# Expert hidden-state buffers doubled by chunk parity, the last hidden transpose and next-block gather copies moved, and constant and small-parameter loads moved between DMA queues

A Trainium2 kernel in raw Bass, reviewed for correctness before it was run.

## The reference

~~~python
import math
import jax, jax.numpy as jnp
from jax import lax
import numpy as np
D_MODEL = 1024
BATCH = 1
SEQ = 256
DEPTH = 2
HEAD_DIM = 64
SB_HEADS = 8
DIFF_HEADS = 4
SB_WIDTH = SB_HEADS * HEAD_DIM
DIFF_QK_WIDTH = DIFF_HEADS * 2 * HEAD_DIM
DIFF_VDIM = 2 * HEAD_DIM
DIFF_WIDTH = DIFF_HEADS * DIFF_VDIM
MIX_WIDTH = SB_WIDTH + DIFF_WIDTH
QKV_WIDTH = 3 * SB_WIDTH + 2 * DIFF_QK_WIDTH + DIFF_WIDTH
SPLITS = [SB_WIDTH, 2 * SB_WIDTH, 3 * SB_WIDTH,
          3 * SB_WIDTH + DIFF_QK_WIDTH, 3 * SB_WIDTH + 2 * DIFF_QK_WIDTH]
Q_BLOCK = 128
N_BUCKETS = 32
MAX_DISTANCE = 128
D_FF_DENSE = 2816
N_EXPERTS = 8
TOP_K = 2
D_FF_EXPERT = 3584
MOE_BLOCK = 128
N_DENSE = (DEPTH + 1) // 2
N_MOE = DEPTH // 2
NORM_EPS = 1e-6
kernel_name = "hybrid_stickbreak_diffattn_moe"
def rms_norm(x, g):
    xf = x.astype(jnp.float32)
    y = xf * lax.rsqrt(jnp.mean(xf * xf, axis=-1, keepdims=True) + NORM_EPS)
    return (y * g.astype(jnp.float32)).astype(x.dtype)
def t5_causal_bucket(n):
    max_exact = N_BUCKETS // 2
    nf = jnp.maximum(n, 1).astype(jnp.float32)
    large = max_exact + (jnp.log(nf / max_exact) / math.log(MAX_DISTANCE / max_exact)
                         * (N_BUCKETS - max_exact)).astype(jnp.int32)
    large = jnp.minimum(large, N_BUCKETS - 1)
    return jnp.where(n < max_exact, n, large)
def stick_breaking_attention(q, k, v):
    S = q.shape[1]
    scale = HEAD_DIM ** -0.5
    outs = []
    for blk in range(S // Q_BLOCK):
        q0 = blk * Q_BLOCK
        kl = q0 + Q_BLOCK
        z = jnp.einsum('bqhd,bkhd->bhqk', q[:, q0:kl], k[:, :kl]).astype(jnp.float32) * scale
        t_pos = q0 + jnp.arange(Q_BLOCK)[:, None]
        s_pos = jnp.arange(kl)[None, :]
        mask = s_pos < t_pos
        log_stay = jnp.where(mask, jax.nn.log_sigmoid(-z), 0.0)
        between = lax.cumsum(log_stay, axis=3, reverse=True) - log_stay
        a = jnp.where(mask, jnp.exp(jax.nn.log_sigmoid(z) + between), 0.0)
        outs.append(jnp.einsum('bhqk,bkhd->bqhd', a.astype(v.dtype), v[:, :kl]))
    return jnp.concatenate(outs, axis=1)
def differential_attention(q, k, v, bias_by_dist, lam):
    S = q.shape[1]
    scale = HEAD_DIM ** -0.5
    outs = []
    for blk in range(S // Q_BLOCK):
        q0 = blk * Q_BLOCK
        kl = q0 + Q_BLOCK
        z = jnp.einsum('bqhcd,bkhcd->bhcqk', q[:, q0:kl], k[:, :kl]).astype(jnp.float32) * scale
        dist = (q0 + jnp.arange(Q_BLOCK)[:, None]) - jnp.arange(kl)[None, :]
        bias = jnp.take(bias_by_dist, jnp.maximum(dist, 0), axis=0)
        z = z + jnp.transpose(bias, (2, 0, 1))[None, :, None]
        z = jnp.where(dist >= 0, z, -jnp.inf)
        p = jax.nn.softmax(z, axis=-1)
        w = p[:, :, 0] - lam * p[:, :, 1]
        outs.append(jnp.einsum('bhqk,bkhe->bqhe', w.astype(v.dtype), v[:, :kl]))
    return jnp.concatenate(outs, axis=1)
def swiglu(h, w_gate, w_up, w_down):
    return (jax.nn.silu(h @ w_gate) * (h @ w_up)) @ w_down
def moe_swiglu(h, router_w, w_gate, w_up, w_down):
    B, S, D = h.shape
    n = B * S
    xf = h.reshape(n, D)
    logits = jnp.dot(xf.astype(jnp.float32), router_w.astype(jnp.float32))
    top_logit, top_idx = lax.top_k(logits, TOP_K)
    gates = jax.nn.softmax(top_logit, axis=-1)
    n_assign = n * TOP_K
    expert_ids = top_idx.reshape(-1)
    token_ids = jnp.arange(n_assign, dtype=jnp.int32) // TOP_K
    order = jnp.argsort(expert_ids)
    sorted_exp = expert_ids[order]
    sorted_tok = token_ids[order]
    sorted_gate = gates.reshape(-1)[order]
    counts = jnp.bincount(expert_ids, length=N_EXPERTS)
    starts = jnp.cumsum(counts) - counts
    padded = (counts + MOE_BLOCK - 1) // MOE_BLOCK * MOE_BLOCK
    pad_ends = jnp.cumsum(padded)
    pad_starts = pad_ends - padded
    dest = pad_starts[sorted_exp] + (jnp.arange(n_assign, dtype=jnp.int32) - starts[sorted_exp])
    n_blocks = -(-n_assign // MOE_BLOCK) + N_EXPERTS
    cap = n_blocks * MOE_BLOCK
    buf = jnp.zeros((cap, D), xf.dtype).at[dest].set(xf[sorted_tok])
    block_exp = jnp.minimum(
        jnp.searchsorted(pad_ends, jnp.arange(n_blocks, dtype=jnp.int32) * MOE_BLOCK, side='right'),
        N_EXPERTS - 1)
    def expert_block(args):
        xb, e = args
        return swiglu(xb, w_gate[e], w_up[e], w_down[e])
    yb = lax.map(expert_block, (buf.reshape(n_blocks, MOE_BLOCK, D), block_exp))
    y = yb.reshape(cap, D)[dest] * sorted_gate[:, None].astype(xf.dtype)
    out = jax.ops.segment_sum(y, sorted_tok, num_segments=n)
    return out.reshape(B, S, D)
def setup_inputs(seed: int = 0) -> dict:
    key = jax.random.key(seed)
    ks = jax.random.split(key, 24)
    f32 = jnp.float32
    nrm = lambda k, shape, s: jax.random.normal(k, shape, f32) * s
    gain = lambda k, shape: 1.0 + 0.02 * jax.random.normal(k, shape, f32)
    return {
        "x": jax.random.normal(ks[0], (BATCH, SEQ, D_MODEL), f32),
        "w_in": nrm(ks[1], (DEPTH, D_MODEL, QKV_WIDTH), D_MODEL ** -0.5),
        "w_out": nrm(ks[2], (DEPTH, MIX_WIDTH, D_MODEL), MIX_WIDTH ** -0.5),
        "attn_norm": gain(ks[3], (DEPTH, D_MODEL)),
        "ffn_norm": gain(ks[4], (DEPTH, D_MODEL)),
        "sb_out_norm": gain(ks[5], (DEPTH, HEAD_DIM)),
        "diff_subln": gain(ks[6], (DEPTH, DIFF_VDIM)),
        "lambda_q1": nrm(ks[7], (DEPTH, HEAD_DIM), 0.1),
        "lambda_k1": nrm(ks[8], (DEPTH, HEAD_DIM), 0.1),
        "lambda_q2": nrm(ks[9], (DEPTH, HEAD_DIM), 0.1),
        "lambda_k2": nrm(ks[10], (DEPTH, HEAD_DIM), 0.1),
        "rel_bias": nrm(ks[11], (N_BUCKETS, DIFF_HEADS), 0.5),
        "dense_w_gate": nrm(ks[12], (N_DENSE, D_MODEL, D_FF_DENSE), D_MODEL ** -0.5),
        "dense_w_up": nrm(ks[13], (N_DENSE, D_MODEL, D_FF_DENSE), D_MODEL ** -0.5),
        "dense_w_down": nrm(ks[14], (N_DENSE, D_FF_DENSE, D_MODEL), D_FF_DENSE ** -0.5),
        "router_w": nrm(ks[15], (N_MOE, D_MODEL, N_EXPERTS), D_MODEL ** -0.5),
        "expert_w_gate": nrm(ks[16], (N_MOE, N_EXPERTS, D_MODEL, D_FF_EXPERT), D_MODEL ** -0.5),
        "expert_w_up": nrm(ks[17], (N_MOE, N_EXPERTS, D_MODEL, D_FF_EXPERT), D_MODEL ** -0.5),
        "expert_w_down": nrm(ks[18], (N_MOE, N_EXPERTS, D_FF_EXPERT, D_MODEL), D_FF_EXPERT ** -0.5),
        "final_norm": gain(ks[19], (D_MODEL,)),
    }
def reference(x, w_in, w_out, attn_norm, ffn_norm, sb_out_norm, diff_subln,
              lambda_q1, lambda_k1, lambda_q2, lambda_k2, rel_bias,
              dense_w_gate, dense_w_up, dense_w_down, router_w,
              expert_w_gate, expert_w_up, expert_w_down, final_norm):
    B, S, _ = x.shape
    bias_by_dist = rel_bias.astype(jnp.float32)[t5_causal_bucket(jnp.arange(S, dtype=jnp.int32))]
    for i in range(DEPTH):
        h = rms_norm(x, attn_norm[i])
        proj = jnp.einsum('bsd,de->bse', h, w_in[i])
        sb_q, sb_k, sb_v, df_q, df_k, df_v = jnp.split(proj, SPLITS, axis=-1)
        sb = stick_breaking_attention(sb_q.reshape(B, S, SB_HEADS, HEAD_DIM),
                                      sb_k.reshape(B, S, SB_HEADS, HEAD_DIM),
                                      sb_v.reshape(B, S, SB_HEADS, HEAD_DIM))
        sb = rms_norm(sb, sb_out_norm[i]).reshape(B, S, SB_WIDTH)
        lambda_init = 0.8 - 0.6 * math.exp(-0.3 * i)
        lam = (jnp.exp(jnp.sum(lambda_q1[i].astype(jnp.float32) * lambda_k1[i].astype(jnp.float32)))
               - jnp.exp(jnp.sum(lambda_q2[i].astype(jnp.float32) * lambda_k2[i].astype(jnp.float32)))
               + lambda_init)
        df = differential_attention(df_q.reshape(B, S, DIFF_HEADS, 2, HEAD_DIM),
                                    df_k.reshape(B, S, DIFF_HEADS, 2, HEAD_DIM),
                                    df_v.reshape(B, S, DIFF_HEADS, DIFF_VDIM),
                                    bias_by_dist, lam)
        df = (rms_norm(df, diff_subln[i]) * (1.0 - lambda_init)).reshape(B, S, DIFF_WIDTH)
        x = x + jnp.einsum('bse,ed->bsd', jnp.concatenate([sb, df], axis=-1), w_out[i])
        h2 = rms_norm(x, ffn_norm[i])
        if i % 2 == 0:
            j = i // 2
            x = x + swiglu(h2, dense_w_gate[j], dense_w_up[j], dense_w_down[j])
        else:
            j = i // 2
            x = x + moe_swiglu(h2, router_w[j], expert_w_gate[j], expert_w_up[j], expert_w_down[j])
    return rms_norm(x, final_norm)
_drawn_inputs = setup_inputs
def setup_inputs(seed=0):
    import zlib
    import numpy as np
    out = dict(_drawn_inputs(seed))
    spreads = {}
    factors = {'lambda_q2': 3.016, 'final_norm': 2.843}
    for name, (base, spread) in spreads.items():
        noise = np.random.default_rng([zlib.crc32(name.encode()), seed]).standard_normal(out[name].shape)
        drawn = base * np.exp(spread * noise) if base else spread * noise
        out[name] = __import__('jax').numpy.asarray(drawn.astype(out[name].dtype))
    for name, factor in factors.items():
        out[name] = (out[name] * factor).astype(out[name].dtype)
    return out
~~~

## The kernel before

This version passed the check below.

Parts that the change does not touch are left out, as marked.

~~~python
from contextlib import ExitStack
import math
import numpy as np
import concourse.bass as bass
from concourse import mybir
F32 = mybir.dt.float32
F32R = mybir.dt.float32r
BF16 = mybir.dt.bfloat16
I32 = mybir.dt.int32
ALU = mybir.AluOpType
ACT = mybir.ActivationFunctionType
AX = mybir.AxisListType
P = 128
D = 1024
S = 256
TT = S // P
KT = D // P
DEPTH = 2
SB_HEADS, DF_HEADS, HD = 8, 4, 64
HALF = SB_HEADS * HD
QKV = 6 * HALF
FD = 2816
FE = 3584
NE = 8
EPS = 1e-6
CH = 512
N_BUCKETS, MAX_DISTANCE = 32, 128
MASKED = -1.0e30
PIECE = 2048
RAW = 7
SPL = 3
D_FULL = FD // CH
D_REST = FD - D_FULL * CH
FT = FD // P
E_CH = FE // CH
PROJ = 12
WOUT = 4
DENSE_GU = 4 * D_FULL + 2
DENSE_DN = FD * D // (P * PIECE)
LAYER1 = PROJ + WOUT + DENSE_GU + DENSE_DN
MOE0 = LAYER1 + PROJ + WOUT
PER_BLOCK = 6 * E_CH
MAX_BLOCKS = S * 2 // P + NE - 1
TAB = MAX_BLOCKS + 1
NOT_CHOSEN = 1000.0
PAIRS = SB_HEADS // 2
ZW = 3 * P
STEPS = DF_HEADS * TT
SIGN = -2 ** 31
C_ID, C_NTRI, C_NONE, C_TRIS, C_ONE, C_IOTA = (P * i for i in range(6))
C_REV = 6 * P
C_E = C_REV + NE
C_LE = C_E + NE
C_B = C_LE + NE * NE
C_OH = C_B + TAB
C_MASKED = C_OH + 384
C_FLIP = C_MASKED + DF_HEADS
C_END = C_FLIP + P
CONSTS = C_OH
# ... lines 60 to 87 left out
def build(nc, x, w_in, w_out, attn_norm, ffn_norm, sb_out_norm, diff_subln, lambda_q1, lambda_k1,
          lambda_q2, lambda_k2, rel_bias, dense_w_gate, dense_w_up, dense_w_down, router_w,
          expert_w_gate, expert_w_up, expert_w_down, final_norm, consts, out):
    with ExitStack() as ctx:
        def sb(name, shape, dt=F32, stack=ctx):
            return stack.enter_context(nc.sbuf_tensor(name, shape, dt))
        def sem(name):
            return ctx.enter_context(nc.semaphore(name))
# ... lines 96 to 111 left out
        ps = ctx.enter_context(nc.psum_tensor("ps", [P, 8, 512], F32))
# ... lines 113 to 115 left out
        with ExitStack() as phase:
# ... lines 117 to 134 left out
            with ExitStack() as early:
# ... lines 136 to 140 left out
                bkt = sb("bkt", [N_BUCKETS + 1, 384 + DF_HEADS], F32, early)
                vrow = sb("vrow", [DF_HEADS, 384], F32, early)
                flip = sb("flip", [P, P], F32, early)
            att = sp_("att", [P, 2, 2, ZW])
            wd = sp_("wd", [P, 2, S])
        with ExitStack() as phase:
            hT_hi = sb("hT_hi", [P, FT, S], F32R, phase)
            hT_lo = sb("hT_lo", [P, FT, S], F32R, phase)
        until_experts.close()
        with ExitStack() as phase:
            def se(name, shape, dt=F32):
                return sb(name, shape, dt, phase)
            xe_hi = se("xe_hi", [P, KT, P], F32R)
            xe_lo = se("xe_lo", [P, KT, P], F32R)
            rows3 = se("rows3", [P, 3, TT, D], BF16)
            onehot = se("onehot", [P, TT, P], BF16)
            hot32 = se("hot32", [P, TT, P])
            onehotT = se("onehotT", [P, TT, P], F32R)
            he_hi = se("he_hi", [P, 4, P], F32R)
            he_lo = se("he_lo", [P, 4, P], F32R)
            ye_hi = se("ye_hi", [P, D], F32R)
            ye_lo = se("ye_lo", [P, D], F32R)
            sil = se("sil", [P, 2, CH])
            hid = se("hid", [P, 2, CH])
            rT = se("rT", [P, KT, S])
            rw = se("rw", [P, KT, NE])
            lgT = se("lgT", [NE, S])
            lg = se("lg", [P, TT, NE])
            lg2 = se("lg2", [P, TT, NE])
            m1 = se("m1", [P, TT])
            m2 = se("m2", [P, TT])
            eq1, rk1, oh1 = se("eq1", [P, TT, NE]), se("rk1", [P, TT, NE]), se("oh1", [P, TT, NE])
# ... lines 173 to 193 left out
            gate = se("gate", [P, TT, TAB])
            ebi = se("ebi", [P, TAB], I32)
            nbi = se("nbi", [P, 1], I32)
        scratch = nc.dram_tensor("bias_scratch", (DF_HEADS, 384), F32, kind="Internal").ap()
        ident = cst[:, C_ID:C_ID + P]
        neg_tri = cst[:, C_NTRI:C_NTRI + P]
        neg_one = cst[:, C_NONE:C_NONE + P]
        iota = cst[:, C_IOTA:C_IOTA + P]
        raw_in = [sem(f"raw_in{i}") for i in range(RAW)]
        hi_ready, lo_ready, piece_used = sem("hi_ready"), sem("lo_ready"), sem("piece_used")
        x_in = [sem("x_in0"), sem("x_in1")]
        cst_in, small_in, lam_ld, bkt_in = (sem(n) for n in ("cst_in", "small_in", "lam_ld", "bkt_in"))
        rw_in = sem("rw_in")
        gain_first, gain_in = sem("gain_first"), sem("gain_in")
        x_done, tile0_done = [sem("x_done0"), sem("x_done1")], sem("tile0_done")
        eps_done, row_rstd_done = sem("eps_done"), sem("row_rstd_done")
        row_ss_done = sem("row_ss_done")
        ss_done, head_sums, head_rstd_done, sb_rows = (sem(n) for n in ("ss_done", "head_sums", "head_rstd_done", "sb_rows"))
        rows_done = [sem("rows_done0"), sem("rows_done1")]
        t_done, t_hi, t_lo = sem("t_done"), sem("t_hi"), sem("t_lo")
        proj_saved, proj_saved2 = sem("proj_saved"), sem("proj_saved2")
        z_done, absz_done, ln_done, sp_done, spm_done, tri_done, a_done, am_done, pv_done = (
            sem(n) for n in ("z_done", "absz_done", "ln_done", "sp_done", "spm_done", "tri_done", "a_done", "am_done", "pv_done"))
        z0_done, zd0_done, v_df_saved = sem("z0_done"), sem("zd0_done"), sem("v_df_saved")
        sbo_saved = sem("sbo_saved")
# ... lines 219 to 267 left out
        ORDER = expert_pieces()
        assert len(ORDER) == PER_BLOCK and PER_BLOCK % RAW == 0 and PER_BLOCK % SPL == 0
        AT = {k: i for i, k in enumerate(ORDER)}
        ROUNDS = PER_BLOCK // RAW
# ... lines 272 to 280 left out
        def split_lo(dve, n, b=None):
            dve.wait_ge(hi_ready, nth(n + 1, b))
            nc.vector.tensor_tensor(w_lo[:, n % SPL, :], raw[:, n % RAW, :],
                                    w_hi[:, n % SPL, :].bitcast(F32), ALU.subtract).then_inc(lo_ready, 1)
        block = ctx.enter_context(nc.Block())
        @block.sync
        def _(sp):
            for t in range(TT):
                sp.dma_start(xs[:, t, :], x[0, t * P:t * P + P, :]).then_inc(x_in[t], 16)
            def load(n, src, b=None):
                if n >= RAW:
                    sp.wait_ge(lo_ready, nth(n - RAW + 1, b))
                dst = raw[:, n % RAW, :].rearrange("p (k n) -> p k n", n=src.shape[-1])
                sp.dma_start(dst, src).then_inc(raw_in[n % RAW], 16)
            for n, src in enumerate(sources):
                load(n, src)
            def load_block(b, e):
                for i, (kind, c, h) in enumerate(ORDER):
                    if kind == "down":
                        src = edown_v[e, :, 4 * c + 2 * h:4 * c + 2 * h + 2, :]
                    else:
                        src = (egate_v if kind == "gate" else eup_v)[e, :, 4 * h:4 * h + 4, c * CH:c * CH + CH]
                    load(MOE0 + i, src.rearrange("e p k n -> (e p) k n"), b)
            load_block(0, slice(0, 1))
            sp.wait_ge(tab_done, 1)
            final = sp.value_load(nbi[0:1, 0:1], min_val=3, max_val=MAX_BLOCKS - 1)
            with sp.Fori(1, final + 1) as b:
                load_block(b, bass.ds(sp.value_load(ebi[0:1, bass.ds(b, 1)], min_val=0, max_val=NE - 1), 1))
            for t in range(TT):
                sp.wait_ge(out_rows, t + 1)
                sp.dma_start(out[0, t * P:t * P + P, :], hn[:, t, :]).then_inc(out_sent, 16)
            sp.wait_ge(out_sent, 16 * TT)
        @block.gpsimd
        def _(pool):
            norms = [attn_norm[0], ffn_norm[0], attn_norm[1], ffn_norm[1], final_norm]
            def load_gain(m):
                pool.wait_ge(rows_done[1], [None, 1, 3, 4, 6][m])
                pool.dma_start(gain[:], norms[m].partition_broadcast(P)).then_inc(gain_in, 16)
            pool.dma_start(bkt[:, 0:384], consts[0:N_BUCKETS + 1, C_OH:C_OH + 384]).then_inc(bkt_in, 16)
            pool.dma_start(bkt[0:N_BUCKETS, 384:384 + DF_HEADS], rel_bias[:, :]).then_inc(bkt_in, 16)
            pool.dma_start(bkt[N_BUCKETS:N_BUCKETS + 1, 384:384 + DF_HEADS],
                           consts[N_BUCKETS:N_BUCKETS + 1, C_MASKED:C_FLIP]).then_inc(bkt_in, 16)
            pool.dma_start(flip[:], consts[:, C_FLIP:C_END]).then_inc(bkt_in, 16)
            for i, v in enumerate((lambda_q1, lambda_q2, lambda_k1, lambda_k2)):
                pool.dma_start(lam_in[:, i], v.rearrange("l d -> (l d)").partition_broadcast(P)).then_inc(lam_ld, 16)
            pool.dma_start(g_sb[:].rearrange("p l d -> p (l d)"),
                           sb_out_norm.rearrange("l d -> (l d)").partition_broadcast(P)).then_inc(small_in, 16)
            pool.dma_start(g_df[:].rearrange("p l d -> p (l d)"),
                           diff_subln.rearrange("l d -> (l d)").partition_broadcast(P)).then_inc(small_in, 16)
            pool.wait_ge(vrow_done, 1)
            pool.dma_start(scratch, vrow[:]).then_inc(scratch_done, 16)
            pool.wait_ge(scratch_done, 16)
            pool.dma_start(bias_up, bass.AP(scratch.tensor, 0, [[1, P], [384, DF_HEADS], [1, S]])).then_inc(bias_in, 16)
            def causal(tile, parity):
                for h in range(2):
                    v = tile[:, parity, h].rearrange("p (a q) -> p a q", q=P)[:, 0:3:2, :]
                    last = nc.gpsimd.affine_select(out=v, in_=v, compare_op=ALU.is_gt, fill=0.0, base=0,
                                                   pattern=[[0, 2], [1, P]], channel_multiplier=-1)
                return last
            for l in range(DEPTH):
                for g in range(PAIRS):
                    i = PAIRS * l + g
                    pool.wait_ge(sp_done, i + 1)
                    causal(spl, g % 2).then_inc(spm_done, 1)
                    pool.wait_ge(a_done, i + 1)
                    causal(att, g % 2).then_inc(am_done, 1)
                    if g == 0 and l == 0:
                        load_gain(1)
                pool.wait_ge(sbo_saved, l + 1)
                pool.wait_ge(small_in, 16 * 2)
                for t in range(TT):
                    h = hn[:, t, 0:HALF].rearrange("p (h d) -> p h d", d=HD)
                    nc.gpsimd.tensor_tensor(h, h, g_sb[:, l, :].unsqueeze(1).to_broadcast([P, SB_HEADS, HD]),
                                            ALU.mult).then_inc(sb_rows, 1)
                if l == 0:
                    load_gain(2)
                    load_gain(3)
            pool.wait_ge(piece_used, MOE0)
            pool.dma_start(rw[:], router_w[0].rearrange("(k p) e -> p k e", p=P)).then_inc(rw_in, 16)
            for t in range(TT):
                pool.wait_ge(rows_done[t], 6)
                nc.gpsimd.tensor_copy(rows3[:, 0, t], hn[:, t]).then_inc(part_done, 1)
            pool.wait_ge(part_done, TT + 1)
            nc.gpsimd.tensor_tensor(rows3[:, 2], hn[:], rows3[:, 1], ALU.subtract).then_inc(rest_done, 1)
            load_gain(4)
        @block.tensor
        def _(pe):
            def mm3(o, s_hi, s_lo, m_hi, m_lo, start, stop):
                pe.matmul(o, s_hi, m_hi, start=start, stop=False, skip_group_check=True)
                pe.matmul(o, s_hi, m_lo, start=False, stop=False, skip_group_check=True)
                return pe.matmul(o, s_lo, m_hi, start=False, stop=stop, skip_group_check=True)
            def piece(n, b=None):
                pe.wait_ge(lo_ready, nth(n + 1, b))
                return w_hi[:, n % SPL, :], w_lo[:, n % SPL, :]
            def columns_out(n, bank, half, k_tiles=4, width=CH):
                hi, lo = piece(n)
                for ct in range(width // P):
# ... lines 378 to 384 left out
            def rows_out(n, bank, half, ends=False):
                hi, lo = piece(n)
                for t in range(TT):
                    for k in range(4):
                        kk = 4 * half + k
                        last = mm3(ps[:, bank + t, :], aT_hi[:, kk, t * P:t * P + P], aT_lo[:, kk, t * P:t * P + P],
                                   hi[:, k * CH:k * CH + CH], lo[:, k * CH:k * CH + CH],
                                   start=(kk == 0), stop=(kk == KT - 1))
                    if ends and t == 0:
                        last.then_inc(tile0_done, 1)
                last.then_inc(piece_used, 1)
            def turn_rows(r, banks=range(4)):
                for t in range(TT):
                    if len(banks) == 4:
                        pe.wait_ge(rows_done[t], r + 1)
                    for j in banks:
                        for q in range(2):
                            last = pe.transpose(ps[:, 4 + j, (2 * q + t) * P:(2 * q + t) * P + P],
                                                hn[:, t, (2 * j + q) * P:(2 * j + q) * P + P], ident)
                        if t == TT - 1:
                            last.then_inc(t_done, 1)
            pe.wait_ge(cst_in, 16)
            for l in range(DEPTH):
                n0 = LAYER1 * l
                turn_rows(3 * l)
                def project(u, bank):
                    for half in range(2):
                        if u == 0:
                            pe.wait_ge(t_lo, 12 * l + 2 + 2 * half)
                        (rows_out if u in (2, 5) else columns_out)(n0 + 2 * u + half, bank, half)
                def z_pair(g):
                    for m in range(2):
                        q = qk_sb[HD * m:HD * m + HD, g, :]
                        k = qk_sb[HD * m:HD * m + HD, 4 + g, :]
                        bank = ps[:, (4, 2)[g % 2] + m, :]
                        pe.matmul(bank[:, 0:S], k[:, 0:P], q, start=True, stop=False, skip_group_check=True)
                        last = pe.matmul(bank[:, S:ZW], k[:, P:S], q[:, P:S], start=False, stop=False, skip_group_check=True)
                        if m == 0:
# ... lines 423 to 442 left out
                if l == 0:
                    pe.wait_ge(bkt_in, 64)
                    pe.matmul(ps[0:DF_HEADS, 7, 0:384], bkt[:, 384:384 + DF_HEADS], bkt[:, 0:384],
                              start=True, stop=True).then_inc(vrow_mm, 1)
# ... lines 447 to 596 left out
            def expert_block(b, first, last_block=False):
                def expert_in(kind, c, half):
# ... lines 599 to 603 left out
                    for k in range(4):
                        kk = 4 * half + k
                        last = mm3(ps[:, bank, :], xe_hi[:, kk, :], xe_lo[:, kk, :], hi[:, k * CH:k * CH + CH],
                                   lo[:, k * CH:k * CH + CH], start=(kk == 0), stop=(kk == KT - 1))
                    last.then_inc(piece_used, 1)
                def turn_hidden(c):
                    pe.wait_ge(ehid_done, b * E_CH + c + 1)
                    for f in range(4):
                        last = pe.transpose(ps[:, 7, f * P:f * P + P], hid[:, c % 2, f * P:f * P + P], ident)
                    last.then_inc(et_done, 1)
                def expert_down(c, half):
                    hi, lo = piece(MOE0 + AT[("down", c, half)], b)
                    if half == 0:
                        pe.wait_ge(eh_lo, b * E_CH + c + 1)
                    for f in range(2):
                        ff = 2 * half + f
                        for o in range(2):
                            at = f * D + o * CH
                            last = mm3(ps[:, 4 + o, :], he_hi[:, ff, :], he_lo[:, ff, :], hi[:, at:at + CH], lo[:, at:at + CH],
                                       start=(c == 0 and ff == 0), stop=(c == E_CH - 1 and ff == 3))
                    last.then_inc(piece_used, 1)
                for c in range(E_CH + 1):
                    if c < E_CH:
                        expert_in("gate", c, 0)
                        expert_in("gate", c, 1)
                    if c == 0 and not first:
                        pe.wait_ge(y_lo, b)
                        pe.wait_ge(hot_saved, b)
                        scatter(0)
                    if c == 1 and not first:
                        pe.wait_ge(sc_added[1], b)
                    if c > 0:
                        turn_hidden(c - 1)
                    if c == 2:
                        for t in range(TT):
                            last = pe.transpose(ps[:, 6, t * P:t * P + P], hot32[:, t, :], ident)
                        last.then_inc(hot_t, 1)
                    if c == E_CH - 1 and not last_block:
                        gather(b + 2)
                    if c < E_CH:
                        expert_in("up", c, 0)
                        expert_in("up", c, 1)
                    if c == 0 and not first:
                        pe.wait_ge(sc_added[0], b)
                        scatter(1)
                    if c > 0:
                        expert_down(c - 1, 0)
                        expert_down(c - 1, 1)
            pe.wait_ge(rest_done, 2)
            gather(1)
            expert_block(0, True)
            pe.wait_ge(tab_done, 1)
            final = pe.value_load(nbi[0:1, 0:1], min_val=3, max_val=MAX_BLOCKS - 1)
            with pe.Fori(1, final) as b:
                expert_block(b, False)
            expert_block(final, False, last_block=True)
            blocks = final + 1
            pe.wait_ge(y_lo, blocks)
            pe.wait_ge(hot_saved, blocks)
            scatter(0)
            scatter(1, 0)
        @block.scalar
        def _(act):
            act.dma_start(gain[:], attn_norm[0].partition_broadcast(P)).then_inc(gain_first, 16)
            act.dma_start(cst[:], consts[:, 0:CONSTS]).then_inc(cst_in, 16)
            steps = [0]
            def link(ins):
                steps[0] += 1
                ins.then_inc(act_chain, 1)
                act.wait_ge(act_chain, steps[0])
            def copy(dst, src, scale=1.0):
                return nc.scalar.activation(dst, src, ACT.Copy, scale=scale)
            def both(banks):
                return banks.rearrange("p a s -> p (a s)")
            def inverse_root(dst, ln, sums, size):
                link(nc.scalar.activation(ln, sums, ACT.Ln, scale=1.0 / size, bias=eps[:, 0:1]))
                return nc.scalar.activation(dst, ln, ACT.Exp, scale=-0.5)
# ... lines 681 to 690 left out
            def turned(r, banks=range(4)):
                for j in banks:
                    act.wait_ge(t_done, 4 * r + j + 1)
                    dst, done = (rT, rT_done) if r == 5 else (aT_hi, t_hi)
                    copy(both(dst[:, 2 * j:2 * j + 2, :]), ps[:, 4 + j, :]).then_inc(done, 1)
            nc.scalar.preload_act_table_set("natural_log_exp_and_others")
            for l in range(DEPTH):
# ... lines 698 to 719 left out
                split_hi(act, n0 + 4)
                copy(both(qk_sb[:, 0:4, :]), both(ps[:, 0:2, :]), HD ** -0.5).then_inc(proj_saved, 1)
                split_hi(act, n0 + 5)
                if l == 0:
# ... lines 724 to 728 left out
                act.wait_ge(piece_used, n0 + 6)
                copy(both(v_sb[:]), both(ps[:, 0:2, :])).then_inc(proj_saved, 1)
                weights(0)
                split_hi(act, n0 + 8)
                stay_logs(1)
                split_hi(act, n0 + 9)
                split_hi(act, n0 + 10)
                copy(both(qk_df[:, 0:4, :]), both(ps[:, 0:2, :]), HD ** -0.5).then_inc(proj_saved, 1)
                weights(1)
                stay_logs(2)
                split_hi(act, n0 + 11)
                split_hi(act, n0 + 12)
                copy(both(qk_df[:, 4:8, :]), both(ps[:, 0:2, :])).then_inc(proj_saved, 1)
                weights(2)
                stay_logs(3)
# ... lines 744 to 754 left out
                act.wait_ge(pv_done, PAIRS * (l + 1))
                nc.scalar.activation(sq, both(ps[:, 6:8, :]), ACT.Square).then_inc(ss_done, 1)
                for i in range(2, STEPS + 3):
                    if i == 2:
# ... lines 759 to 762 left out
                    if j >= 0:
                        act.wait_ge(wt_done, STEPS * l + j + 1)
                        copy(wT[:, j % 2, 0:P * (j % 2 + 1)], ps[:, 2 + j % 2, 0:P * (j % 2 + 1)]).then_inc(wt_saved, 1)
                    if 3 <= i < STEPS:
                        exponentials(i)
                    if i == STEPS + 1:
                        turned(3 * l + 1, range(2))
                act.wait_ge(pvd_done, l + 1)
                nc.scalar.activation(sq, both(ps[:, 6:8, :]), ACT.Square).then_inc(ss_done, 1)
                act.wait_ge(head_sums, 2 * l + 2)
                inverse_root(head_rstd[:, 0:8], head_ln[:, 0:8], head_ss[:, 0:8], 2 * HD).then_inc(head_rstd_done, 1)
# ... lines 774 to 780 left out
                if l == 0:
                    for n in range(D_FULL + 1):
# ... lines 783 to 792 left out
                        h = hn[:, n % 2, 0:width]
                        nc.scalar.activation(h, both(ps[:, bank:bank + 2, :])[:, 0:width], ACT.Silu).then_inc(silu_done, 1)
                        if last_chunk:
                            split_hi(act, PROJ + WOUT + DENSE_GU + 2)
                        act.wait_ge(hid_done, n + 1)
                        copy(both(hT_hi[:, 4 * n:4 * n + width // S, :]), h).then_inc(hT_hi_done, 1)
                    for i in range(PROJ + WOUT + DENSE_GU + 3, LAYER1 + 2):
                        split_hi(act, i)
                    nc.scalar.preload_act_table_set("natural_log_exp_and_others")
            act.wait_ge(rest_done, 1)
            copy(rows3[:, 1], hn[:]).then_inc(part_done, 1)
            act.wait_ge(gap_done, 1)
            nc.scalar.activation(ed[:], dm[:], ACT.Exp).then_inc(ge_done, 1)
            nc.scalar.preload_act_table(ACT.Silu)
            def gathered(count):
                for j in range(2):
                    act.wait_ge(ga_done, (count - 1) * 2 + j + 1)
                    copy(both(xe_hi[:, 4 * j:4 * j + 4, :]), ps[:, 1 + 2 * j, :]).then_inc(ga_hi, 1)
            def output_hi(b):
                act.wait_ge(piece_used, nth(MOE0, b))
                copy(ye_hi[:], both(ps[:, 4:6, :])).then_inc(y_hi, 1)
            def expert_block(b, first, last_block=False):
                def hi_of(kind, c, half):
# ... lines 816 to 820 left out
                for c in range(E_CH + 1):
                    if c < E_CH:
                        hi_of("gate", c, 0)
                    if c < 2:
                        hi_of("gate", c, 1)
                    if c > 0:
                        silu(c - 1)
                    elif not first:
                        output_hi(b)
                    if 2 <= c < E_CH:
                        hi_of("gate", c, 1)
                    if c < E_CH:
                        hi_of("up", c, 0)
                        hi_of("up", c, 1)
                    else:
                        hi_of("down", c - 1, 0)
                        if not last_block:
                            gathered(b + 2)
                    if c > 0:
                        act.wait_ge(et_done, b * E_CH + c)
                        copy(both(he_hi[:]), ps[:, 7, :]).then_inc(eh_hi, 1)
                        if c < E_CH:
                            hi_of("down", c - 1, 0)
                        hi_of("down", c - 1, 1)
            gathered(1)
            expert_block(0, True)
            act.wait_ge(tab_done, 1)
            final = act.value_load(nbi[0:1, 0:1], min_val=3, max_val=MAX_BLOCKS - 1)
            with act.Fori(1, final) as b:
                expert_block(b, False)
            expert_block(final, False, last_block=True)
            blocks = final + 1
            nc.scalar.preload_act_table_set("natural_log_exp_and_others")
            output_hi(blocks)
            row_norms(4)
        @block.vector
        def _(dve):
# ... lines 858 to 862 left out
            V = nc.vector
            def both(banks):
                return banks.rearrange("p a s -> p (a s)")
            def mean_square(v, sums, size):
# ... lines 867 to 882 left out
            def turned(r, banks=range(4)):
                for j in banks:
                    dve.wait_ge(t_hi, 4 * r + j + 1)
                    V.tensor_tensor(both(aT_lo[:, 2 * j:2 * j + 2, :]), ps[:, 4 + j, :],
                                    both(aT_hi[:, 2 * j:2 * j + 2, :]).bitcast(F32), ALU.subtract).then_inc(t_lo, 1)
            V.memset(eps[:], EPS).then_inc(eps_done, 1)
            for l in range(DEPTH):
# ... lines 890 to 908 left out
                if l == 0:
                    dve.wait_ge(lam_ld, 16 * 4)
                    link(V.tensor_tensor(lam_pr[:], lam_in[:, 0:2], lam_in[:, 2:4], ALU.mult))
                    V.tensor_reduce(lam_s[:], lam_pr[:], AX.X, ALU.add).then_inc(lam_sum, 1)
                split_lo(dve, n0 + 3)
                split_lo(dve, n0 + 4)
                if l == 0:
                    dve.wait_ge(vrow_mm, 1)
                    V.tensor_copy(vrow[:], ps[0:DF_HEADS, 7, 0:384]).then_inc(vrow_done, 1)
                dve.wait_ge(piece_used, n0 + 4)
                V.tensor_copy(both(qk_sb[:, 4:8, :]), both(ps[:, 2:4, :])).then_inc(proj_saved2, 1)
                split_lo(dve, n0 + 5)
                minus_abs(0)
# ... lines 922 to 929 left out
                if l == 0:
                    dve.wait_ge(bias_mm, 1)
                    V.tensor_copy(bias[:].rearrange("p h k -> p (h k)"), both(ps[:, 6:8, :])).then_inc(bias_done, 1)
                minus_abs(1)
                split_lo(dve, n0 + 8)
# ... lines 935 to 967 left out
                dve.wait_ge(piece_used, n0 + 12)
                V.tensor_copy(both(v_df[:]), both(ps[:, 0:2, :])).then_inc(v_df_saved, 1)
                if l == 0:
                    dve.wait_ge(small_in, 16 * 2)
                    for i in range(DEPTH):
                        V.tensor_scalar(g_df[:, i, :], g_df[:, i, :], 1.0 - lambda_init(i), None, ALU.mult)
# ... lines 974 to 1006 left out
                for t in range(TT):
                    V.tensor_tensor(rows(HALF, t, DF_HEADS), rows(HALF, t, DF_HEADS),
                                    g_df[:, l, :].unsqueeze(1).to_broadcast([P, DF_HEADS, 2 * HD]), ALU.mult).then_inc(rows_done[t], 1)
                split_lo(dve, n0 + 15)
                turned(3 * l + 1, range(2, 4))
# ... lines 1012 to 1025 left out
                if l == 0:
# ... lines 1027 to 1029 left out
                    for n in range(D_FULL + 1):
# ... lines 1031 to 1040 left out
                        h = hn[:, n % 2, 0:width]
                        V.tensor_tensor(h, h, both(ps[:, bank:bank + 2, :])[:, 0:width], ALU.mult).then_inc(hid_done, 1)
                        if last_chunk:
                            split_lo(dve, PROJ + WOUT + DENSE_GU + 2)
                        dve.wait_ge(hT_hi_done, n + 1)
                        V.tensor_tensor(both(hT_lo[:, 4 * n:4 * n + width // S, :]), h,
                                        both(hT_hi[:, 4 * n:4 * n + width // S, :]).bitcast(F32),
                                        ALU.subtract).then_inc(hT_lo_done, 1)
                    for i in range(PROJ + WOUT + DENSE_GU + 3, LAYER1 + 1):
                        split_lo(dve, i)
                    for t in range(TT):
                        if t == 0:
                            dve.wait_ge(tile0_done, 2)
                        else:
                            dve.wait_ge(piece_used, LAYER1)
                        V.tensor_tensor(xs[:, t, :], xs[:, t, :], both(ps[:, 2 * t:2 * t + 2, :]), ALU.add).then_inc(x_done[t], 1)
                    for t in range(TT):
                        normalise(2, t)
# ... lines 1059 to 1061 left out
            dve.wait_ge(t_done, 24)
            V.tensor_tensor(hn[:], hn[:], rows3[:, 0], ALU.subtract).then_inc(rest_done, 1)
            def row(a, width=NE):
                return cst[:, a:a + width]
# ... lines 1066 to 1080 left out
            V.tensor_tensor(chosen[:], oh1[:], oh2[:], ALU.add).then_inc(chosen_done, 1)
            V.tensor_tensor(dm[:], m2[:], m1[:], ALU.subtract).then_inc(gap_done, 1)
            dve.wait_ge(pos_done, 1)
            link(V.tensor_scalar(posm0[:].rearrange("p t e -> p (t e)"), ps[:, 1, 0:TT * NE], NOT_CHOSEN, None, ALU.add))
# ... lines 1085 to 1121 left out
            def block_columns():
                for t in range(TT):
# ... lines 1124 to 1126 left out
                    link(V.scalar_tensor_tensor(out=sel[:, t, :], in0=local[:], scalar=-float(P), in1=sel0[:, t, :],
                                                op0=ALU.mult, op1=ALU.add))
            def gathered(halves_before):
                for j in range(2):
                    dve.wait_ge(ga_hi, halves_before + j + 1)
                    V.tensor_tensor(both(xe_lo[:, 4 * j:4 * j + 4, :]), ps[:, 1 + 2 * j, :],
                                    both(xe_hi[:, 4 * j:4 * j + 4, :]).bitcast(F32), ALU.subtract).then_inc(ga_lo, 1)
            def output_lo(b):
                dve.wait_ge(y_hi, b)
                V.tensor_tensor(ye_lo[:], both(ps[:, 4:6, :]), ye_hi[:].bitcast(F32), ALU.subtract).then_inc(y_lo, 1)
            def add_back(b, t, bank=6):
                dve.wait_ge(sc_done[t], b)
                return V.scalar_tensor_tensor(out=xs[:, t, :], in0=both(ps[:, bank:bank + 2, :]),
                                              scalar=gate[:, t, bass.ds(b - 1, 1)], in1=xs[:, t, :], op0=ALU.mult, op1=ALU.add)
            def expert_block(b, first, last_block=False):
# ... lines 1142 to 1144 left out
                for c in range(E_CH + 1):
# ... lines 1146 to 1149 left out
                    if c > 0:
                        dve.wait_ge(esilu_done, b * E_CH + c)
                        V.tensor_tensor(hid[:, (c - 1) % 2, :], sil[:, (c - 1) % 2, :], ps[:, 2 + (c - 1) % 2, :],
                                        ALU.mult).then_inc(ehid_done, 1)
                    elif not first:
                        output_lo(b)
                    if c == 1 and not first:
                        add_back(b, 1).then_inc(sc_added[1], 1)
                    if 2 <= c < E_CH:
                        lo_of("gate", c, 1)
                    if c < E_CH:
                        lo_of("up", c, 0)
                        if c == 0 and not first:
                            add_back(b, 0).then_inc(sc_added[0], 1)
                        lo_of("up", c, 1)
                    else:
                        lo_of("down", c - 1, 0)
                        if not last_block:
                            gathered(b * 2 + 2)
                    if c > 0:
                        dve.wait_ge(eh_hi, b * E_CH + c)
                        V.tensor_tensor(both(he_lo[:]), ps[:, 7, :], both(he_hi[:]).bitcast(F32), ALU.subtract).then_inc(eh_lo, 1)
                    if c == 2:
                        dve.wait_ge(hot_t, b + 1)
                        V.tensor_copy(onehotT[:].rearrange("p t s -> p (t s)"), ps[:, 6, 0:TT * P]).then_inc(hot_saved, 1)
                    if first and c == 1:
                        gates()
                    if first and c == 2:
                        block_list()
                    if first and c == 3:
                        block_columns()
                    if c == 4 and not last_block:
                        one_hot(lambda t: sel[:, t, bass.ds(b + 1, 1)])
                    if 0 < c < E_CH:
                        lo_of("down", c - 1, 0)
                    if c > 0:
                        lo_of("down", c - 1, 1)
            gathered(0)
            expert_block(0, True)
            dve.wait_ge(tab_done, 1)
            final = dve.value_load(nbi[0:1, 0:1], min_val=3, max_val=MAX_BLOCKS - 1)
            with dve.Fori(1, final) as b:
                expert_block(b, False)
            expert_block(final, False, last_block=True)
            blocks = final + 1
            output_lo(blocks)
            add_back(blocks, 0).then_inc(x_done[0], 1)
            add_back(blocks, 1, 0).then_inc(x_done[1], 1)
            for t in range(TT):
                normalise(4, t)
_INS = ["x", "w_in", "w_out", "attn_norm", "ffn_norm", "sb_out_norm", "diff_subln", "lambda_q1", "lambda_k1",
        "lambda_q2", "lambda_k2", "rel_bias", "dense_w_gate", "dense_w_up", "dense_w_down", "router_w",
        "expert_w_gate", "expert_w_up", "expert_w_down", "final_norm"]
def kernel(**inputs):
# ... lines 1204 to 1208 left out
    args = [nc.dram_tensor(n, a.shape, mybir.dt.from_np(a.dtype), kind="ExternalInput").ap() for n, a in arrays.items()]
    out = nc.dram_tensor("out_x", (1, S, D), F32, kind="ExternalOutput").ap()
# ... lines 1211 to 1214 left out
~~~

## The change

The change shortens two stalls. At start-up only the identity block of the constants is loaded first, on the scalar queue, so the first transposes can begin; the other constants and small parameters go out on the sync queue between the first weight pieces. In each expert block, the last chunk's hidden state is transposed between the two halves of the previous chunk's down projection, using two `he_hi`/`he_lo` buffers chosen by chunk parity. The split of the next block's gathered tokens moves behind the last down-weight splits, so those are not delayed.

~~~diff
--- before.py
+++ after.py
@@ -155,10 +155,10 @@
             rows3 = se("rows3", [P, 3, TT, D], BF16)
             onehot = se("onehot", [P, TT, P], BF16)
             hot32 = se("hot32", [P, TT, P])
             onehotT = se("onehotT", [P, TT, P], F32R)
-            he_hi = se("he_hi", [P, 4, P], F32R)
-            he_lo = se("he_lo", [P, 4, P], F32R)
+            he_hi = se("he_hi", [P, 2, 4, P], F32R)
+            he_lo = se("he_lo", [P, 2, 4, P], F32R)
             ye_hi = se("ye_hi", [P, D], F32R)
             ye_lo = se("ye_lo", [P, D], F32R)
             sil = se("sil", [P, 2, CH])
             hid = se("hid", [P, 2, CH])
@@ -202,8 +202,9 @@
         raw_in = [sem(f"raw_in{i}") for i in range(RAW)]
         hi_ready, lo_ready, piece_used = sem("hi_ready"), sem("lo_ready"), sem("piece_used")
         x_in = [sem("x_in0"), sem("x_in1")]
         cst_in, small_in, lam_ld, bkt_in = (sem(n) for n in ("cst_in", "small_in", "lam_ld", "bkt_in"))
+        ident_in = sem("ident_in")
         rw_in = sem("rw_in")
         gain_first, gain_in = sem("gain_first"), sem("gain_in")
         x_done, tile0_done = [sem("x_done0"), sem("x_done1")], sem("tile0_done")
         eps_done, row_rstd_done = sem("eps_done"), sem("row_rstd_done")
@@ -291,10 +292,26 @@
                 if n >= RAW:
                     sp.wait_ge(lo_ready, nth(n - RAW + 1, b))
                 dst = raw[:, n % RAW, :].rearrange("p (k n) -> p k n", n=src.shape[-1])
                 sp.dma_start(dst, src).then_inc(raw_in[n % RAW], 16)
+            def small_loads():
+                sp.dma_start(bkt[:, 0:384], consts[0:N_BUCKETS + 1, C_OH:C_OH + 384]).then_inc(bkt_in, 16)
+                sp.dma_start(bkt[0:N_BUCKETS, 384:384 + DF_HEADS], rel_bias[:, :]).then_inc(bkt_in, 16)
+                sp.dma_start(bkt[N_BUCKETS:N_BUCKETS + 1, 384:384 + DF_HEADS],
+                             consts[N_BUCKETS:N_BUCKETS + 1, C_MASKED:C_FLIP]).then_inc(bkt_in, 16)
+                sp.dma_start(flip[:], consts[:, C_FLIP:C_END]).then_inc(bkt_in, 16)
+                for i, v in enumerate((lambda_q1, lambda_q2, lambda_k1, lambda_k2)):
+                    sp.dma_start(lam_in[:, i], v.rearrange("l d -> (l d)").partition_broadcast(P)).then_inc(lam_ld, 16)
+                sp.dma_start(g_sb[:].rearrange("p l d -> p (l d)"),
+                             sb_out_norm.rearrange("l d -> (l d)").partition_broadcast(P)).then_inc(small_in, 16)
+                sp.dma_start(g_df[:].rearrange("p l d -> p (l d)"),
+                             diff_subln.rearrange("l d -> (l d)").partition_broadcast(P)).then_inc(small_in, 16)
             for n, src in enumerate(sources):
                 load(n, src)
+                if n == 0:
+                    sp.dma_start(cst[:, P:CONSTS], consts[:, P:CONSTS]).then_inc(cst_in, 16)
+                if n == 1:
+                    small_loads()
             def load_block(b, e):
                 for i, (kind, c, h) in enumerate(ORDER):
                     if kind == "down":
                         src = edown_v[e, :, 4 * c + 2 * h:4 * c + 2 * h + 2, :]
@@ -315,19 +332,8 @@
             norms = [attn_norm[0], ffn_norm[0], attn_norm[1], ffn_norm[1], final_norm]
             def load_gain(m):
                 pool.wait_ge(rows_done[1], [None, 1, 3, 4, 6][m])
                 pool.dma_start(gain[:], norms[m].partition_broadcast(P)).then_inc(gain_in, 16)
-            pool.dma_start(bkt[:, 0:384], consts[0:N_BUCKETS + 1, C_OH:C_OH + 384]).then_inc(bkt_in, 16)
-            pool.dma_start(bkt[0:N_BUCKETS, 384:384 + DF_HEADS], rel_bias[:, :]).then_inc(bkt_in, 16)
-            pool.dma_start(bkt[N_BUCKETS:N_BUCKETS + 1, 384:384 + DF_HEADS],
-                           consts[N_BUCKETS:N_BUCKETS + 1, C_MASKED:C_FLIP]).then_inc(bkt_in, 16)
-            pool.dma_start(flip[:], consts[:, C_FLIP:C_END]).then_inc(bkt_in, 16)
-            for i, v in enumerate((lambda_q1, lambda_q2, lambda_k1, lambda_k2)):
-                pool.dma_start(lam_in[:, i], v.rearrange("l d -> (l d)").partition_broadcast(P)).then_inc(lam_ld, 16)
-            pool.dma_start(g_sb[:].rearrange("p l d -> p (l d)"),
-                           sb_out_norm.rearrange("l d -> (l d)").partition_broadcast(P)).then_inc(small_in, 16)
-            pool.dma_start(g_df[:].rearrange("p l d -> p (l d)"),
-                           diff_subln.rearrange("l d -> (l d)").partition_broadcast(P)).then_inc(small_in, 16)
             pool.wait_ge(vrow_done, 1)
             pool.dma_start(scratch, vrow[:]).then_inc(scratch_done, 16)
             pool.wait_ge(scratch_done, 16)
             pool.dma_start(bias_up, bass.AP(scratch.tensor, 0, [[1, P], [384, DF_HEADS], [1, S]])).then_inc(bias_in, 16)
@@ -402,12 +408,14 @@
                             last = pe.transpose(ps[:, 4 + j, (2 * q + t) * P:(2 * q + t) * P + P],
                                                 hn[:, t, (2 * j + q) * P:(2 * j + q) * P + P], ident)
                         if t == TT - 1:
                             last.then_inc(t_done, 1)
-            pe.wait_ge(cst_in, 16)
+            pe.wait_ge(ident_in, 16)
             for l in range(DEPTH):
                 n0 = LAYER1 * l
                 turn_rows(3 * l)
+                if l == 0:
+                    pe.wait_ge(cst_in, 16)
                 def project(u, bank):
                     for half in range(2):
                         if u == 0:
                             pe.wait_ge(t_lo, 12 * l + 2 + 2 * half)
@@ -618,9 +626,9 @@
                     for f in range(2):
                         ff = 2 * half + f
                         for o in range(2):
                             at = f * D + o * CH
-                            last = mm3(ps[:, 4 + o, :], he_hi[:, ff, :], he_lo[:, ff, :], hi[:, at:at + CH], lo[:, at:at + CH],
+                            last = mm3(ps[:, 4 + o, :], he_hi[:, c % 2, ff, :], he_lo[:, c % 2, ff, :], hi[:, at:at + CH], lo[:, at:at + CH],
                                        start=(c == 0 and ff == 0), stop=(c == E_CH - 1 and ff == 3))
                     last.then_inc(piece_used, 1)
                 for c in range(E_CH + 1):
                     if c < E_CH:
@@ -631,9 +639,9 @@
                         pe.wait_ge(hot_saved, b)
                         scatter(0)
                     if c == 1 and not first:
                         pe.wait_ge(sc_added[1], b)
-                    if c > 0:
+                    if 0 < c < E_CH:
                         turn_hidden(c - 1)
                     if c == 2:
                         for t in range(TT):
                             last = pe.transpose(ps[:, 6, t * P:t * P + P], hot32[:, t, :], ident)
@@ -647,8 +655,10 @@
                         pe.wait_ge(sc_added[0], b)
                         scatter(1)
                     if c > 0:
                         expert_down(c - 1, 0)
+                        if c == E_CH - 1:
+                            turn_hidden(c)
                         expert_down(c - 1, 1)
             pe.wait_ge(rest_done, 2)
             gather(1)
             expert_block(0, True)
@@ -663,10 +673,10 @@
             scatter(0)
             scatter(1, 0)
         @block.scalar
         def _(act):
+            act.dma_start(cst[:, C_ID:C_ID + P], consts[:, C_ID:C_ID + P]).then_inc(ident_in, 16)
             act.dma_start(gain[:], attn_norm[0].partition_broadcast(P)).then_inc(gain_first, 16)
-            act.dma_start(cst[:], consts[:, 0:CONSTS]).then_inc(cst_in, 16)
             steps = [0]
             def link(ins):
                 steps[0] += 1
                 ins.then_inc(act_chain, 1)
@@ -833,16 +843,16 @@
                         hi_of("up", c, 0)
                         hi_of("up", c, 1)
                     else:
                         hi_of("down", c - 1, 0)
-                        if not last_block:
-                            gathered(b + 2)
                     if c > 0:
                         act.wait_ge(et_done, b * E_CH + c)
-                        copy(both(he_hi[:]), ps[:, 7, :]).then_inc(eh_hi, 1)
+                        copy(both(he_hi[:, (c - 1) % 2]), ps[:, 7, :]).then_inc(eh_hi, 1)
                         if c < E_CH:
                             hi_of("down", c - 1, 0)
                         hi_of("down", c - 1, 1)
+                    if c == E_CH and not last_block:
+                        gathered(b + 2)
             gathered(1)
             expert_block(0, True)
             act.wait_ge(tab_done, 1)
             final = act.value_load(nbi[0:1, 0:1], min_val=3, max_val=MAX_BLOCKS - 1)
@@ -1163,13 +1173,12 @@
                             add_back(b, 0).then_inc(sc_added[0], 1)
                         lo_of("up", c, 1)
                     else:
                         lo_of("down", c - 1, 0)
-                        if not last_block:
-                            gathered(b * 2 + 2)
                     if c > 0:
                         dve.wait_ge(eh_hi, b * E_CH + c)
-                        V.tensor_tensor(both(he_lo[:]), ps[:, 7, :], both(he_hi[:]).bitcast(F32), ALU.subtract).then_inc(eh_lo, 1)
+                        V.tensor_tensor(both(he_lo[:, (c - 1) % 2]), ps[:, 7, :], both(he_hi[:, (c - 1) % 2]).bitcast(F32),
+                                        ALU.subtract).then_inc(eh_lo, 1)
                     if c == 2:
                         dve.wait_ge(hot_t, b + 1)
                         V.tensor_copy(onehotT[:].rearrange("p t s -> p (t s)"), ps[:, 6, 0:TT * P]).then_inc(hot_saved, 1)
                     if first and c == 1:
@@ -1183,8 +1192,10 @@
                     if 0 < c < E_CH:
                         lo_of("down", c - 1, 0)
                     if c > 0:
                         lo_of("down", c - 1, 1)
+                    if c == E_CH and not last_block:
+                        gathered(b * 2 + 2)
             gathered(0)
             expert_block(0, True)
             dve.wait_ge(tab_done, 1)
             final = dve.value_load(nbi[0:1, 0:1], min_val=3, max_val=MAX_BLOCKS - 1)
~~~

## The check

The check is the build for the chip, then a run in the instruction-level simulator with its race detector on. The run must end, and the outputs must be finite and agree with the reference within bounds. The ways it can end:

A. it passes
B. a data race: two accesses to the same memory (SBUF, PSUM or DRAM) that nothing orders, a PSUM bank conflict among them
C. a semaphore race: a wait that different increments can meet, or an increment or clear that is not ordered with a wait and can change what the wait sees
D. deadlock or hang: instructions wait on each other for ever, whether the build finds the cycle, the simulator stops, or the run times out
E. NaN or inf turns up in an output or on the way
F. wrong values: finite, but they differ from the reference by more than the check allows
G. a read of memory that was never written or still holds another tile's data, or an access out of bounds
H. the build refuses the kernel: no space, an operand or instruction that the hardware rules do not allow, or a check of the builder such as low-precision accumulation
I. the chip stops the program with an error

## The review, before the run

E_CH is 7 and a block has 42 pieces. From the split order, `down(5,0)`, `down(5,1)`, `down(6,0)`, `down(6,1)` are pieces 38 to 41. The weight ring has SPL = 3 slots. The split code is left out; the ring size implies that splitting piece n needs pieces up to n-3 used.

**Deadlock around the moved `turn_hidden(6)`.** PE now runs down(5,0), turn_hidden(6), down(5,1).
- The transpose waits `ehid_done >= 7b+7`. Vector reaches that product after `lo_of("down", 5, 1)`.
- That needs the high split of piece 39, which needs only piece 36 (up(6,0)) used.
- silu(6) and the product need up(6,1), piece 37. PE issues it before down(5,0).
- ScalarE then splits piece 40 (needs 37), waits `et_done` 7b+7, and splits piece 41 (needs 38, already finished).
- No edge points back to down(5,1), so there is no cycle. Each block still makes seven `et_done`, `eh_hi` and `eh_lo` increments.

**PSUM bank 7.** turn_hidden(6) overwrites the bank holding chunk 5. The preceding `expert_down(5,0)` waited `eh_lo` at 7b+6. VectorE's subtraction had therefore read the bank, and ScalarE's copy came before it through `eh_hi`. In the next block, scatter and turn_hidden(0) follow `expert_down(6,0)`, which waited 7b+7. Down products use banks 4 and 5, so the transpose between them does not disturb the accumulation.

**`he_hi`/`he_lo` parity.** This place deserves the least trust.
- he(6) goes into slot 0 while down(5,1) still reads slot 1. Slot 0's last readers were pieces 32 and 33, long finished.
- Seven is odd, so chunk 6 of one block and chunk 0 of the next both use slot 0. The chunk 0 copy follows the split of up(1,1) in the new block, which is beyond pieces 40 and 41 by more than the ring. It also waits for an `et_done` issued after those matmuls.
- Writers use `(c - 1) % 2`. The reader is called with c-1 and uses its own `c % 2`, so the indices agree.

**`hid` and `sil`.** hid(6) reuses chunk 4's slot after its transpose. Chunk 0 of the next block is written after VectorE waited `eh_hi` 7b+7, which implies turn_hidden(6) is done.

**`gathered` moved later.** Banks 1 and 3 are filled at c = 6, while gate(6) and up(6) use banks 0 and 2. The `xe_hi` writes now follow the split of piece 41, so up(6,1) has finished reading. The next block must wait on `ga_lo` before gate(0); those lines are left out, but the semaphore counts are unchanged. The old code put the gather ahead of `eh_lo`, so a hidden reliance on that order is the residual risk.

**Constants.** The two DMAs cover columns 0:P and P:CONSTS without overlap. The first transposes read only `ident` and wait `ident_in`. PE waits `cst_in` before any projection, so later readers on VectorE inherit the order through PE increments.

**Small loads.**
- `bkt_in` still gets four increments of 16 against a wait of 64.
- `lam_ld` gets four against 64, and `small_in` two against 32. All are full totals, so no partial count can satisfy a wait.
- The loads are issued after piece 1, before the first blocking load at n = 7. The sync queue cannot starve them.
- They neither cast nor transpose. A partition broadcast was already issued from the scalar queue, so HWDGE accepts them.
- Reuse of the `early` memory was guarded by these semaphores and not by Pool order.

**Space.** The two tiles add 4 KiB per partition. The visible expert tiles come to about 60 KB. The ring buffers, `xs`, `hn`, constants and gain come to about 130 KB. The sum is under the roughly 208 KiB that the Trainium skill's SBUF page gives as usable. Shifted expert buffers overlay tiles finished before `piece_used` reaches MOE0.

**Numerics.** The arithmetic is unchanged; the same products accumulate in the same order.

Chances: A 90, B 4, C 1, D 2, E 0.5, F 1, G 0.5, H 1, I 0.

Forecast: A

## The result

The version passed the check. It also gave the right result on a Trainium2 chip.

## Which parts matter

Each of these was run through the same check:

- the change without its part at lines 295 to 329 (from `for n, src in enumerate(sources):`) of the kernel before: deadlocked ("DeadlockException: Deadlock detected! / simulate(): machine quiescent with 11 timeline(s) still parked — deadlock: /   core 0 I-585: parked on SemWait { wait: SyncWait { sync_type: semaphore, id: 160, ant_name: Some("vrow_done"), wait_mode: sem_ge_imm, wait_value: Some(1), wait_reg: None }, receive_overhead_ns: 8 }")
- the change without its part at lines 406 to 622 (from `pe.wait_ge(cst_in, 16)`) of the kernel before: was refused by the build ("AssertionError: matmul output partition dimension mismatch: expected 512 (lhsT free dimension), but got 128 /   line 662, in _: expert_block(0, True) /   line 656, in expert_block: expert_down(c - 1, 0)")
- the change without its part at lines 667 to 841 (from `act.dma_start(gain[:], attn_norm[0].partition_broadcast(P)).then_inc(g`) of the kernel before: was refused by the build ("ValueError: Input dims and shape must have the same length. input_dims = [["p"], ["a"], ["s"]], input_shape = [128, 2, 4, 128] /   line 675, in build: @block.scalar /   line 858, in _: expert_block(0, True)")

## Why

The version held: it passed the check and gave the right result on a chip. The rest explains which lines carry that.

**Two hidden-state buffers.** PE now issues `expert_down(c - 1, 0)`, `turn_hidden(c)`, `expert_down(c - 1, 1)` at c = 6. `et_done` for chunk 6 can therefore arrive while down(5,1) still has to read `he_hi` and `he_lo`. The copy into `he_hi[:, (c - 1) % 2]` at c = 7 goes into slot 0, and down(5,1) reads slot 1.

With a single buffer, ScalarE would pass `act.wait_ge(et_done, b * E_CH + c)` with nothing ordering its write after down(5,1). That would be a data race (not run).

Seven chunks is odd, so chunk 6 and the next block's chunk 0 share slot 0. There the next block's own `et_done` gives the order, since PE issues that transpose after both halves of down(6).

**Bank 7 and the gather banks.** `expert_down(5,0)` waits `eh_lo`, so both readers of chunk 5's transpose are finished before `turn_hidden(6)` writes the bank. `turn_hidden(5)` stays early at c = 6, ahead of `gather(b + 2)`. Its `ehid_done` wait shows that chunk 5's product in bank 3 was read before the gather overwrites it.

**No cycle.** PE's new wait for chunk 6's product precedes down(5,1) in PE's order. VectorE makes that product at the start of c = 7, after `lo_of("down", 5, 1)`. Counting the split calls, that is piece 39, whose ring slot was last held by piece 36, used earlier on PE. ScalarE's later split of piece 41 reuses the slot of piece 38, which is down(5,0), ahead of the transpose.

**Moved `gathered`.** It now runs after the split of piece 41 instead of piece 40. Either way up(6,1), piece 37, has released `xe_hi` and `xe_lo`. The next block's wait on `ga_lo` is in lines left out.

**Start-up loads.** The first left-out run restores the small loads to Pool but drops the load of `cst[:, P:CONSTS]`, the only increment of `cst_in`. PE stops at `pe.wait_ge(cst_in, 16)`, which stands before the matmul that raises `vrow_mm`. VectorE's `dve.wait_ge(vrow_mm, 1)` stands before the copy that raises `vrow_done`. The printed wait on `vrow_done` matches Pool's `pool.wait_ge(vrow_done, 1)` in the code. The message prints one of 11 parked timelines; the chain back to `cst_in` is read from the code.

`small_loads()` comes after piece 1, before the first blocking load at n = 7. Placed after the whole loop, it would leave VectorE at `dve.wait_ge(lam_ld, 16 * 4)`, ahead of its split of piece 3, while the load of piece 10 waits for that split: a deadlock (not run).

**Shapes.** The other two runs show that the new dimension must be indexed on both sides. Without the PE part, the matmul was refused with "expected 512 (lhsT free dimension), but got 128". Without the ScalarE part, `both` was refused for a four-dimensional input.

**Not settled.** Both refusals came at build time, so they say nothing of the `ident_in` wait or of `% 2` as an ordering device. No run isolates the moved `turn_hidden` or the moved `gathered`. Nothing shown measures whether the change is faster.

## On a chip

This version gave the right result on a Trainium2 chip, so for those inputs the question left by the simulator is answered. What stays open is timing: the Trainium skill's DMA page says completion is not FIFO per issuing engine, and the code's waits on full totals (`cst_in` 16, `bkt_in` 64, `lam_ld` 64, `small_in` 32) are what make that harmless. Other inputs, with different expert block counts, are not shown.

## The review in hindsight

The forecast was right. The deciding step was numbering the pieces: down(5) at 38 and 39 and down(6) at 40 and 41. This showed that PE's new wait for chunk 6 needs no use of a piece by PE later than up(6,1), piece 37, which PE issues before that wait. The parity argument across blocks, with an odd count of seven chunks, closed the other serious suspicion.

One step was thinner than it reads. "Reuse of the `early` memory was guarded by these semaphores and not by Pool order" is stated as a finding, though the writers that reuse that memory are not traced. It proved sound by the pass and not by the argument.

The review also did not mention that `turn_hidden(5)` stays ahead of `gather(b + 2)` at c = 6, which orders the gather's writes after the reads of chunk 5's product. Its remark on `gathered` covered `xe_hi` but not that bank reuse.

## What to carry to other kernels

When a producer is moved ahead of the last consumer of the previous trip, number the ring pieces and check two things: that the buffer has a second slot whose last readers are ordered before the new write, and that no new wait depends on something the waiting engine issues after it. Where the trip count is odd, check the parity slot across the outer loop as well. When one load is split in two, make sure each semaphore still has an increment for every wait: the run without the second constants load deadlocked, and the wait it printed was on `vrow_done`, which the code shows Pool waiting for, two steps from `cst_in`.
